# A change to a kernel

A Trainium2 kernel in raw Bass. Each change is traced through the code before it is run; then its result is given, and at the end why.

## The inputs

From the reference program:

~~~python
D_MODEL = 1024
BATCH = 1
SEQ = 256
DEPTH = 2
MIX_A = 512
SGU_GROUPS = 4
SGU_DG = MIX_A // SGU_GROUPS
CHUNK = 128
N_Q_HEADS = 8
N_KV_HEADS = 2
HEAD_DIM = 64
GQ = N_Q_HEADS // N_KV_HEADS
MIX_B = N_Q_HEADS * HEAD_DIM
MIX_WIDTH = MIX_A + MIX_B
WINDOW = 128
BLOCK = 128
N_BUCKETS = 32
MAX_DISTANCE = 128
D_FF = 2816
IN_COLS = 2 * MIX_A + MIX_B + 2 * N_KV_HEADS * HEAD_DIM
EPS = 1e-6
NEG_INF = -1e30
kernel_name = "hybrid_sgu_swa_macaron_encoder"
_drawn_inputs = setup_inputs
def setup_inputs(seed: int = 0) -> dict:
    key = jax.random.key(seed)
    ks = jax.random.split(key, 20)
    f = jnp.float32
    nrm = lambda k, shape, scale: jax.random.normal(k, shape, f) * scale
    gain = lambda k, shape: 1.0 + 0.05 * jax.random.normal(k, shape, f)
    return {
        "x": jax.random.normal(ks[0], (BATCH, SEQ, D_MODEL), f),
        "ffn1_norm": gain(ks[1], (DEPTH, D_MODEL)),
        "ffn1_w_in": nrm(ks[2], (DEPTH, D_MODEL, 2 * D_FF), D_MODEL ** -0.5),
        "ffn1_w_out": nrm(ks[3], (DEPTH, D_FF, D_MODEL), D_FF ** -0.5),
        "mix_norm": gain(ks[4], (DEPTH, D_MODEL)),
        "w_mix_in": nrm(ks[5], (DEPTH, D_MODEL, IN_COLS), D_MODEL ** -0.5),
        "sgu_norm": gain(ks[6], (DEPTH, MIX_A)),
        "sgu_w": nrm(ks[7], (DEPTH, SGU_GROUPS, CHUNK, CHUNK), 0.5 * CHUNK ** -0.5),
        "sgu_b": gain(ks[8], (DEPTH, SGU_GROUPS, CHUNK)),
        "q_norm": gain(ks[9], (DEPTH, HEAD_DIM)),
        "k_norm": gain(ks[10], (DEPTH, HEAD_DIM)),
        "sink": nrm(ks[11], (DEPTH, N_Q_HEADS), 0.5),
        "rel_bias": nrm(ks[12], (N_BUCKETS, N_Q_HEADS), 0.5),
        "w_mix_out": nrm(ks[13], (DEPTH, MIX_WIDTH, D_MODEL), MIX_WIDTH ** -0.5),
        "ffn2_norm": gain(ks[14], (DEPTH, D_MODEL)),
        "ffn2_w_in": nrm(ks[15], (DEPTH, D_MODEL, 2 * D_FF), D_MODEL ** -0.5),
        "ffn2_w_out": nrm(ks[16], (DEPTH, D_FF, D_MODEL), D_FF ** -0.5),
    }
def setup_inputs(seed=0):
    import zlib
    import numpy as np
    out = dict(_drawn_inputs(seed))
    spreads = {}
    factors = {'sgu_norm': 3.929, 'q_norm': 8.0, 'k_norm': 8.0, 'sink': 8.0}
    for name, (base, spread) in spreads.items():
        noise = np.random.default_rng([zlib.crc32(name.encode()), seed]).standard_normal(out[name].shape)
        drawn = base * np.exp(spread * noise) if base else spread * noise
        out[name] = __import__('jax').numpy.asarray(drawn.astype(out[name].dtype))
    for name, factor in factors.items():
        out[name] = (out[name] * factor).astype(out[name].dtype)
    return out
~~~

## The kernel

This version passes the check below. Parts that the changes do not touch are left out, as marked.

~~~python
from contextlib import ExitStack
import numpy as np
import concourse.bass as bass
from concourse import mybir
F32 = mybir.dt.float32
F32R = mybir.dt.float32r
BF16 = mybir.dt.bfloat16
ACT = mybir.ActivationFunctionType
ALU = mybir.AluOpType
AX_X = mybir.AxisListType.X
P = 128
EPS = 1e-6
# ... lines 13 to 41 left out
def by_tokens(v):
    return v.rearrange("p k (i n) -> p k i n", n=32)
def by_channel(v):
    return v.rearrange("p (i k n) -> p k i n", i=4, n=32)
# ... lines 46 to 54 left out
FILLS = ["k0", "k1", "q0", "q1", "p0a", "p0b", "p1a", "p1b", "p2a", "p2b", "p3a", "p3b"]
ROW_HALVES = (slice(0, 64), slice(64, 128))
# ... lines 57 to 61 left out
def encoder(nc, x, ffn1_norm, ffn1_w_in, ffn1_w_out, mix_norm, w_mix_in, sgu_norm, sgu_w, sgu_b,
            q_norm, k_norm, sink, rel_bias, w_mix_out, ffn2_norm, ffn2_w_in, ffn2_w_out, out):
    _, S, D = x.shape
    DEPTH = ffn1_w_in.shape[0]
    DFF = ffn1_w_out.shape[1]
    NCH = DFF // FC
    MIX_A = sgu_norm.shape[1]
    NG = sgu_w.shape[1]
    HD = q_norm.shape[1]
    NH = sink.shape[1]
    KT = D // P
    assert S == 2 * P and NCH == 11 and D == 1024 and MIX_A == 512 and NH == 8 and HD == 64 and NG == 4
    w_in = [w.rearrange("l (k p) n -> l p k n", p=P) for w in (ffn1_w_in, ffn2_w_in)]
    w_out = [w.rearrange("l (k p) n -> l p k n", p=P) for w in (ffn1_w_out, ffn2_w_out)]
    mix_in = w_mix_in.rearrange("l (k p) n -> l p k n", p=P)
    mix_out = w_mix_out.rearrange("l (k p) n -> l p k n", p=P)
    x_tiles = x.rearrange("b (t p) d -> (b t) p d", p=P)
# ... lines 79 to 84 stand in the diff
    with ExitStack() as ctx:
        def sb(name, shape, dt=F32):
            return ctx.enter_context(nc.sbuf_tensor(name, shape, dt))
        def bank(name):
            return ctx.enter_context(nc.psum_tensor(name, [P, 512], F32))
        def sem(name):
            return ctx.enter_context(nc.semaphore(name))
# ... lines 92 to 94 left out
        xs = sb("xs", [P, 2, D])
        xT = sb("xT", [P, KT, 2, S], F32R)
        xT_hi, xT_lo = xT[:, :, 0, :], xT[:, :, 1, :]
        hT_hi = sb("hT_hi", [P, 2, 2, S], F32R)
        hT_lo = sb("hT_lo", [P, 2, 2, S], F32R)
        small = sb("small", [P, 4, FC])
        gate, h = small[:, 0:2, :], small[:, 2:4, :]
        pT = small[:, :, :].rearrange("p (a b) n -> p a (b n)", a=2)
# ... lines 103 to 109 stand in the diff
        kd = sb("kd", [P, 2, 2, P])
        qT_hi = sb("qT_hi", [P, 2, 4, P], F32R)
        kT_hi = sb("kT_hi", [P, 2, S], F32R)
# ... lines 113 to 125 left out
        gcur = sb("gcur", [P, 3 * KT + 2 + NG])
        G_Q, G_K, G_B = 3 * KT, 3 * KT + 1, 3 * KT + 2
# ... lines 128 to 143 left out
        TR = [bank("TR0"), bank("TR1")]
# ... lines 145 to 180 left out
        half_sum = sem("half_sum")
        quarter_sum = sem("quarter_sum")
# ... lines 183 to 188 stand in the diff
        ms_done = sem("ms_done")
        inv_done = sem("inv_done")
# ... lines 191 to 220 left out
        def n_unit(L, p, j=0):
            return L * LAYER_UNITS + j * 6 + (nth(p) + 1)
        def n_used(L, p, j=0):
            return L * LAYER_UNITS + j * 6 + (SLOTS + nth(p) + 1)
        def n_slot_free(L, p, j=0):
# ... lines 226 to 228 left out
        def n_raw_free(L, p, j=0):
# ... lines 230 to 233 left out
        def n_loaded(L, p, j=0):
            k = p // RAW - (1 if p > EMPTY and p % RAW == EMPTY % RAW else 0)
            return L * (32 * RAW_UNITS[p % RAW]) + j * 64 + 32 * (k + 1)
        def n_ffn(L, f, c, t, j=0):
            return L * (4 * NCH) + j * 4 + (2 * NCH * f + 2 * c + t + 1)
        def n_gu(L, f, c, j=0):
            return L * (2 * NCH) + j * 2 + (NCH * f + c + 1)
        def n_turned(L, f, c, j=0):
            return L * (2 * (NCH - 2)) + j * 2 + ((NCH - 2) * f + c)
        def n_hT(L, f, c, t):
# ... lines 244 to 249 stand in the diff
            return L * 6 + (2 * q + t + 1)
        def n_of(L, names, name):
# ... lines 252 to 254 left out
        def _(sp):
            def load(L, p, parts, j=0):
                sp.wait_ge(lo_ready, n_raw_free(L, p, j))
                sp.sem_inc(turns_sp, 1)
                dst = raw[:, p % RAW, :]
                for d, s in parts(dst):
                    sp.dma_start(d, s).then_inc(unit_loaded[p % RAW], 16)
            def load_in(L, f, c, u, j=0):
                def parts(dst):
                    d = dst.rearrange("p (k g n) -> p k g n", k=4, g=2)
                    for g in range(2):
                        cols = bass.ds(j * (2 * FC) + (g * DFF + c * FC), FC)
                        yield d[:, :, g, :], w_in[f][bass.ds(L, 1), :, 4 * u:4 * u + 4, cols][0]
                load(L, pos_in(f, c, u), parts, j)
            def load_first(L, u, parts=(0, 1)):
                if 0 in parts:
                    sp.wait_ge(lo_ready, n_raw_free(L, u))
                    sp.sem_inc(turns_sp, 1)
                d = raw[:, u, :].rearrange("p (k g n) -> p k g n", k=4, g=2)
                for part in parts:
                    landed, ks = (first_loaded, unit_loaded)[part][u], slice(2 * part, 2 * part + 2)
                    for g in range(2):
                        sp.dma_start(d[:, ks, g, :], w_in[0][L, :, 4 * u + 2 * part:4 * u + 2 * part + 2,
                                                             g * DFF:g * DFF + FC]).then_inc(landed, 16)
            def load_out(L, f, c, j=0):
                def parts(dst):
                    for kk in range(2):
                        yield (dst[:, kk * D:(kk + 1) * D],
                               w_out[f][bass.ds(L, 1), :, bass.ds(j * 4 + (2 * c + kk), 1), :][0, :, 0, :])
                load(L, pos_out(f, c), parts, j)
            def load_mix(L, p, col, width, k0):
                def parts(dst):
                    n = UNIT // width // 2
                    d = dst.rearrange("p (k n) -> p k n", n=width)
                    for i in range(2):
                        yield (d[:, i * n:(i + 1) * n, :],
                               mix_in[bass.ds(L, 1), :, k0 + i * n:k0 + (i + 1) * n, col:col + width][0])
                load(L, p, parts)
            def load_mix_out(L, i):
                def parts(dst):
                    for kk in range(2):
                        yield dst[:, kk * D:(kk + 1) * D], mix_out[bass.ds(L, 1), :, OUT_TILES[i] + kk, :][0]
                load(L, POS_OUT + i, parts)
            def store_a(L, t):
                sp.wait_ge(a_turned, L * 2 + (t + 1))
                sp.dma_start(a_rows[L, t], qs[:, t, :]).then_inc(a_stored, 16)
            def load_a(L, t):
                sp.wait_ge(a_stored, L * 32 + 16 * (t + 1))
                for j in range(4):
                    src = bass.AP(a_rows.tensor, (2 * L + t) * P * MIX_A + j * P,
                                  [[MIX_A, 32], [32 * MIX_A, 4], [1, P]])
                    sp.dma_start(gv[32 * j:32 * j + 32, t, :].rearrange("p (i n) -> p i n", i=4), src
                                 ).then_inc(a_loaded[t], 16)
            def store_h(L, f, c, j=0):
                sp.wait_ge(h_turned, n_turned(L, f, c, j))
                sp.dma_start(h_rows, h_turns).then_inc(h_stored, 16)
            def load_h(L, f, c, j=0):
                sp.wait_ge(h_stored, 16 * n_turned(L, f, c, j))
                for g in range(4):
# ... lines 314 to 319 stand in the diff
                    load_in(L, f, c + 1, 1, j)
                    if c >= 2:
                        store_h(L, f, c - 1, j)
# ... lines 323 to 328 stand in the diff
                    store_h(L, f, 1)
                    load_in(L, f, 3, 1)
                    load_h(L, f, 1)
                    load_out(L, f, 2)
                    chunk(3)
                    with sp.Fori(0, 3) as j:
                        chunk(4, j)
                        chunk(5, j)
                else:
                    with sp.Fori(0, 4) as j:
# ... lines 339 to 341 left out
                if after is not None:
                    after()
                store_h(L, f, 9)
                load_h(L, f, 9)
            sp.dma_start(xs[:, 0, :], x_tiles[0]).then_inc(x_loaded[0], 16)
            load_first(0, 0)
            load_first(0, 1, (0,))
            sp.dma_start(xs[:, 1, :], x_tiles[1]).then_inc(x_loaded[1], 16)
            load_first(0, 1, (1,))
            for L in range(DEPTH):
# ... lines 352 to 367 left out
            for t, half in ((0, 0), (0, 1), (1, 0)):
                sp.wait_ge(x_new, n_x_new(DEPTH - 1, 2, t, half))
                cols = slice(half * 512, (half + 1) * 512)
                sp.dma_start(out_tiles[t][:, cols], xs[:, t, cols]).then_inc(stored, 16)
            sp.wait_ge(x_new, n_x_new(DEPTH - 1, 2, 1, 1))
            sp.dma_start(out_tiles[1][:, 512:768], xs[:, 1, 512:768]).then_inc(stored, 16)
            sp.wait_ge(stored, 80)
        @block.gpsimd
        def _(pool):
# ... lines 377 to 391 left out
            def inverse_rms(L, q, t):
                pool.wait_ge(ms_done, n_inv(L, q, t))
                rsqrt(L, inv[:, t:t + 1], ms[:, t:t + 1], mean[:, 30 + t:31 + t], D, 1).then_inc(inv_done, 1)
# ... lines 395 to 401 left out
            for r0, v in ((16, mix_norm), (32, ffn2_norm)):
                pool.dma_start(rows[r0:r0 + 2 * KT, :], v.rearrange("l (k p) -> (l k) p", p=P)).then_inc(rows_loaded, 16)
            for r0, v in ((48, q_norm), (50, k_norm)):
                pool.dma_start(rows[r0:r0 + 2, :].rearrange("l (a d) -> l a d", a=2),
                               v.unsqueeze(1).to_broadcast([DEPTH, 2, HD])).then_inc(head_rows_loaded, 16)
# ... lines 407 to 415 left out
            pool.dma_start(bias_rows, brow.unsqueeze(1).to_broadcast([NH, COPIES, RELS])).then_inc(bias_stored, 16)
            for i in range(P // COPIES):
                pool.wait_ge(units_used, n_used(0, BIAS_AFTER + 3 * i))
                pool.wait_ge(bias_stored, 16)
                src = bass.AP(bias_rows.tensor, P - 1 - COPIES * i, [[RELS - 1, COPIES], [COPIES * RELS, NH], [1, 3 * P]])
                pool.dma_start(bias[COPIES * i:COPIES * (i + 1), :, :], src).then_inc(bias_loaded, 16)
            for L in range(DEPTH):
# ... lines 423 to 427 left out
                pool.dma_start(sgain[:, :], sgu_norm[bass.ds(L, 1), :].partition_broadcast(P)[:, 0, :]).then_inc(mix_params, 16)
                pool.dma_start(sinks[:, :], sink[bass.ds(L, 1), :].partition_broadcast(P)[:, 0, :]).then_inc(mix_params, 16)
# ... lines 430 to 443 left out
        def _(act):
            def split(L, p, j=0):
                act.wait_ge(unit_loaded[p % RAW], n_loaded(L, p, j))
                act.wait_ge(units_used, n_slot_free(L, p, j))
                act.activation(w_hi[:, p % SLOTS, :], raw[:, p % RAW, :], ACT.Copy).then_inc(hi_ready, 1)
            def split_first(L, p):
                act.wait_ge(first_loaded[p], 32 * (L + 1))
                act.wait_ge(units_used, n_slot_free(L, p))
                act.activation(w_hi[:, p, 0:UNIT // 2], raw[:, p, 0:UNIT // 2], ACT.Copy).then_inc(half_hi, 1)
            def split_rest(L, p):
                act.wait_ge(unit_loaded[p], n_loaded(L, p))
                act.activation(w_hi[:, p, UNIT // 2:], raw[:, p, UNIT // 2:], ACT.Copy).then_inc(hi_ready, 1)
            def silu(L, f, c, t, j=0):
                if t == 0:
                    act.wait_ge(gu_ready, n_gu(L, f, c, j))
                else:
                    act.wait_ge(units_used, n_used(L, pos_in(f, c, 1), j))
                if c == 0:
                    act.wait_ge(inv_done, n_inv(L, 2 * f, t))
                act.activation(gate[:, t, :], GU[c % 2][t][:, 0:FC], ACT.Silu, scale=inv[:, t:t + 1]).then_inc(silu_done, 1)
            def take_hT(L, f, c, t):
                act.wait_ge(hT_psum, n_hT(L, f, c, t))
                act.activation(hT_hi[:, 0, :, t * P:(t + 1) * P],
                               HT[c][t][:, 0:FC].rearrange("p (k n) -> p k n", k=2), ACT.Copy).then_inc(hT_hi_done, 1)
            def round_h(L, f, c, j=0):
                act.wait_ge(h_loaded, 64 * n_turned(L, f, c, j))
                for kk in range(2):
                    act.activation(h_as_tokens(hT_hi[:, c % 2, kk, :]), h_as_loaded(h_cols, kk), ACT.Copy
                                   ).then_inc(hT_hi_done, 1)
            def sum_squares(L, ph, t):
                if ph < 0:
                    act.wait_ge(x_loaded[t], 16)
                else:
                    act.wait_ge(x_new, n_x_new(L, ph, t, 1))
# ... lines 478 to 483 stand in the diff
                    act.activation(xT_hi[:, 4 * half:4 * half + 4, t * P:(t + 1) * P],
                                   xg[:, half, :].rearrange("p (k n) -> p k n", k=4), ACT.Copy).then_inc(xT_hi_done, 1)
            def ffn(L, f, after):
                def chunk(c, j=0):
# ... lines 488 to 490 left out
                    split(L, pos_in(f, c + 1, 1), j)
                    silu(L, f, c, 0, j)
# ... lines 493 to 505 stand in the diff
                take_hT(L, f, 0, 1)
                chunk(1)
# ... lines 508 to 512 left out
                silu(L, f, 10, 0)
                if after is not None:
                    split(L, after[0])
                elif L < DEPTH - 1:
# ... lines 517 to 519 left out
                if after is not None:
                    split(L, after[1])
                elif L < DEPTH - 1:
                    split_first(L + 1, 1)
                    split_rest(L + 1, 1)
                silu(L, f, 10, 1)
                take_hT(L, f, 10, 1)
                if after is None and L == DEPTH - 1:
                    act.wait_ge(x_new, n_x_new(L, 2, 1, 1) + 1)
                    act.dma_start(out_tiles[1][:, 768:1024], xs[:, 1, 768:1024]).then_inc(stored, 16)
                    return
                sum_squares(L, 2 * f, 0)
                if after is None:
                    if L < DEPTH - 1:
                        take_xT(L, 3, 0)
# ... lines 535 to 541 stand in the diff
                    act.wait_ge(proj_ready, n_of(L, PROJ, name[:-1]))
                else:
                    last = {"KV": POS_KV, "Q": POS_Q + 1, "V": POS_V + 1, "U": POS_U + 1}[name[:-1]]
# ... lines 545 to 560 left out
            def evacuate(L, name, dst, width=512, scale=1.0):
                n = FILLS.index(name)
                act.wait_ge(tr_filled, n_of(L, FILLS, name))
                src = TR[n % 2][:, 0:width]
                if len(dst.shape) == 3:
                    src = src.rearrange("p (k n) -> p k n", k=dst.shape[1])
                act.activation(dst, src, ACT.Copy, scale=scale).then_inc(tr_act, 1)
            def take_o(L, t):
                act.wait_ge(pv_ready, L * 4 + (2 * t + 2))
                act.activation(xT_hi[:, 4:8, t * P:(t + 1) * P], PV[:, :].rearrange("p (k n) -> p k n", k=4),
                               ACT.Copy).then_inc(o_hi_done, 1)
            def take_a(L, t):
                act.wait_ge(a_loaded[t], (L + 1) * 64)
                act.activation(by_tokens(xT_hi[:, 0:4, t * P:(t + 1) * P]), by_channel(gv[:, t, :]),
                               ACT.Copy).then_inc(a_hi_done, 1)
            def exps(L, r):
                t, half = divmod(r, 2)
                act.wait_ge(scores_biased, L * 4 + (r + 1))
                for i in range(4):
                    c = t * NH + 4 * half + i
                    act.activation(sc[:, r % 2, i, :], sc[:, r % 2, i, :], ACT.Exp, bias=nmx[:, c:c + 1],
# ... lines 582 to 584 left out
            act.dma_start(rows[0:2 * KT, :], ffn1_norm.rearrange("l (k p) -> (l k) p", p=P)).then_inc(gain_loaded, 16)
            take_xT(0, 0, 0, (0,))
            split_first(0, 0)
            take_xT(0, 0, 0, (1,))
            split_rest(0, 0)
# ... lines 590 to 597 stand in the diff
                take(L, "KV0", kv[:, 0, :], ACT.Copy, 4 * HD)
                take_squares(L, "K0", 2 * HD)
                split(L, POS_V)
                split(L, POS_V + 1)
                take(L, "KV1", kv[:, 1, :], ACT.Copy, 4 * HD)
                take_squares(L, "K1", 2 * HD)
                split(L, POS_U)
                take(L, "Q0", qs[:, 0, :], ACT.Copy, MIX_A)
                take_squares(L, "Q0", MIX_A)
                evacuate(L, "k0", kT_hi[:, :, 0:P], 2 * P, gcur[:, G_K:G_K + 1])
                evacuate(L, "k1", kT_hi[:, :, P:2 * P], 2 * P, gcur[:, G_K:G_K + 1])
                evacuate(L, "q0", qT_hi[:, 0, :, :], 512, gcur[:, G_Q:G_Q + 1])
                take(L, "Q1", qs[:, 1, :], ACT.Copy, MIX_A)
# ... lines 611 to 613 left out
                evacuate(L, "q1", qT_hi[:, 1, :, :], 512, gcur[:, G_Q:G_Q + 1])
# ... lines 615 to 634 left out
                split(L, FFN_BASE[1])
                take_a(L, 1)
# ... lines 637 to 644 stand in the diff
            steps = 0
            def step(ins):
# ... lines 647 to 650 left out
            def split(L, p, j=0):
                dve.wait_ge(hi_ready, n_unit(L, p, j))
                dve.tensor_tensor(w_lo[:, p % SLOTS, :], raw[:, p % RAW, :], w_hi[:, p % SLOTS, :].bitcast(F32),
                                  ALU.subtract).then_inc(lo_ready, 1)
            def split_first(L, p):
                dve.wait_ge(half_hi, L * 2 + (p + 1))
                dve.tensor_tensor(w_lo[:, p, 0:UNIT // 2], raw[:, p, 0:UNIT // 2], w_hi[:, p, 0:UNIT // 2].bitcast(F32),
                                  ALU.subtract).then_inc(half_lo, 1)
            def split_rest(L, p):
                dve.wait_ge(hi_ready, n_unit(L, p))
                dve.tensor_tensor(w_lo[:, p, UNIT // 2:], raw[:, p, UNIT // 2:], w_hi[:, p, UNIT // 2:].bitcast(F32),
                                  ALU.subtract).then_inc(lo_ready, 1)
            def multiply(L, f, c, t, j=0):
                dve.wait_ge(silu_done, n_ffn(L, f, c, t, j))
                up, silu_ = GU[c % 2][t][:, FC:2 * FC], gate[:, t, :]
                if c in (0, 10):
                    dve.scalar_tensor_tensor(out=h[:, t, :], in0=up, scalar=0.5, in1=silu_, op0=ALU.mult, op1=ALU.mult
                                             ).then_inc(h_done, 1)
                    return
                for kk in range(2):
                    to = h_blocks.rearrange("p (g t k n) -> p t k g n", g=4, t=2, k=2)[:, t, kk, :, :]
                    last = dve.scalar_tensor_tensor(out=to, in0=up[:, kk * P:(kk + 1) * P].rearrange("p (g n) -> p g n", g=4),
                                                    scalar=0.5,
                                                    in1=silu_[:, kk * P:(kk + 1) * P].rearrange("p (g n) -> p g n", g=4),
                                                    op0=ALU.mult, op1=ALU.mult)
                last.then_inc(h_done, 1)
# ... lines 677 to 679 left out
            def rest_h(L, f, c, j=0):
                for kk in range(2):
                    dve.wait_ge(hT_hi_done, n_ffn(L, f, c, kk, j))
                    dve.tensor_tensor(h_as_tokens(hT_lo[:, c % 2, kk, :]), h_as_loaded(h_cols, kk),
                                      h_as_tokens(hT_hi[:, c % 2, kk, :]).bitcast(F32), ALU.subtract).then_inc(hT_lo_done, 1)
            def take_hT(L, f, c, t):
                dve.wait_ge(hT_hi_done, n_ffn(L, f, c, t))
                cols = slice(t * P, (t + 1) * P)
                dve.tensor_tensor(hT_lo[:, 0, :, cols], HT[c][t][:, 0:FC].rearrange("p (k n) -> p k n", k=2),
                                  hT_hi[:, 0, :, cols].bitcast(F32), ALU.subtract).then_inc(hT_lo_done, 1)
            def residual(L, ph, t):
                if t == 0:
                    dve.wait_ge(acc_ready, L * 3 + (ph + 1))
                elif ph == 1:
                    dve.wait_ge(units_used, n_used(L, POS_OUT + 3))
                else:
                    if ph == 2 and L == DEPTH - 1:
                        dve.wait_ge(units_used, n_used(L, pos_out(1, 9)))
                        xq = xs[:, 1, 768:1024]
                        dve.scalar_tensor_tensor(out=xq, in0=acc[1][1][:, 256:512], scalar=inv[:, 1:2], in1=xq,
                                                 op0=ALU.mult, op1=ALU.add).then_inc(part_added, 1)
                        dve.wait_ge(part_added, 1)
                    dve.wait_ge(half_sum, L * 2 + (ph // 2 + 1))
                for half in range(2):
                    if t == 1 and half == 1 and ph == 2 and L == DEPTH - 1:
                        for q in range(2):
# ... lines 706 to 710 left out
                            dve.scalar_tensor_tensor(out=xq, in0=(acc[1][1], U[0])[q][:, 0:256],
                                                     scalar=inv[:, 1:2], in1=xq,
                                                     op0=ALU.mult, op1=ALU.add).then_inc(x_new, 1)
                        return
                    if t == 1 and half == 1 and ph != 1:
                        dve.wait_ge(units_used, n_used(L, pos_out(ph // 2, 10)))
                        dve.sem_inc(turns_dve, 1)
# ... lines 718 to 726 stand in the diff
                dve.tensor_tensor(xg[:, half, :].rearrange("p (k n) -> p k n", k=4),
                                  TR[half][:, :].rearrange("p (k n) -> p k n", k=4), gain, ALU.mult).then_inc(xg_done, 1)
            def take_xT_lo(L, q, t, half):
                dve.wait_ge(xT_hi_done, n_tran(L, q, t, half))
                ks, cols = slice(4 * half, 4 * half + 4), slice(t * P, (t + 1) * P)
                dve.tensor_tensor(xT_lo[:, ks, cols], xg[:, half, :].rearrange("p (k n) -> p k n", k=4),
                                  xT_hi[:, ks, cols].bitcast(F32), ALU.subtract).then_inc(xT_lo_done, 1)
            def take_xT(L, q, t):
                for half in range(2):
                    take_xg(L, q, t, half)
                for half in range(2):
                    take_xT_lo(L, q, t, half)
            def layer_gains(L):
                for c, src in ((0, 2 * KT), (KT, 4 * KT), (2 * KT, KT)):
                    dve.tensor_copy(gcur[:, c:c + KT], gall[:, bass.ds(L * KT + src, KT)])
                dve.tensor_scalar(gcur[:, G_Q:G_Q + 1], gall[:, bass.ds(L + 48, 1)], float(HD) ** -0.5, None, ALU.mult)
                dve.tensor_copy(gcur[:, G_K:G_K + 1], gall[:, bass.ds(L + 50, 1)])
                step(dve.tensor_copy(gcur[:, G_B:G_B + NG], gall[:, bass.ds(L * NG + 52, NG)]))
            def ffn(L, f, after):
                def chunk(c, j=0):
# ... lines 747 to 749 left out
                    if L == 0 and f == 0 and c == 1:
                        dve.wait_ge(rows_T, 2)
                        step(dve.tensor_copy(gall[:, 2 * KT:NROW], C0[:, 2 * KT:NROW]))
                        dve.sem_inc(gain_taken, 1)
                    split(L, pos_in(f, c + 1, 1), j)
                    multiply(L, f, c, 0, j)
                    multiply(L, f, c, 1, j)
# ... lines 757 to 768 stand in the diff
                take_hT(L, f, 0, 1)
                chunk(1)
                with dve.Fori(0, 4) as j:
# ... lines 772 to 777 left out
                multiply(L, f, 10, 0)
                if after is not None:
                    split(L, after[0])
                elif L < DEPTH - 1:
# ... lines 782 to 784 left out
                multiply(L, f, 10, 1)
                if after is not None:
                    split(L, after[1])
                elif L < DEPTH - 1:
# ... lines 789 to 792 left out
                if after is None:
                    if L < DEPTH - 1:
                        take_xT(L, 3, 0)
                else:
                    take_xT(L, 1, 0)
# ... lines 798 to 811 left out
            def scale_q(L, t):
                dve.wait_ge(rstd_done, n_of(L, NORMED, f"Q{t}"))
                qv = qs[:, t, :].rearrange("p (h d) -> p h d", h=NH)
                dve.tensor_tensor(qv, qv, rstd[:, 4 + 8 * t:12 + 8 * t].unsqueeze(2).to_broadcast([P, NH, HD]),
                                  ALU.mult).then_inc(q_normed, 1)
# ... lines 817 to 824 left out
            def biased(L, r):
# ... lines 826 to 838 left out
                dve.tensor_tensor(sd[:, c:c + 4], sinks[:, 4 * half:4 * half + 4], mx[:, c:c + 4],
                                  ALU.subtract).then_inc(scores_biased, 1)
# ... lines 841 to 861 left out
            def take_o_lo(L, t):
                dve.wait_ge(o_hi_done, L * 2 + (t + 1))
                cols = slice(t * P, (t + 1) * P)
                dve.tensor_tensor(xT_lo[:, 4:8, cols], PV[:, :].rearrange("p (k n) -> p k n", k=4),
                                  xT_hi[:, 4:8, cols].bitcast(F32), ALU.subtract).then_inc(o_lo_done, 1)
            def gated(L, t):
                dve.wait_ge(sg_ready, L * 2 + (t + 1))
                dve.wait_ge(proj_taken, n_of(L, TAKEN, f"U{t}"))
                for g in range(NG):
                    cols = slice(g * P, (g + 1) * P)
                    last = dve.scalar_tensor_tensor(out=gv[:, t, :].rearrange("p (j g n) -> p g j n", j=4, g=NG)[:, g, :, :],
                                                    in0=SG[:, cols].rearrange("p (j n) -> p j n", j=4),
                                                    scalar=gcur[:, G_B + g:G_B + g + 1],
                                                    in1=qs[:, t, cols].rearrange("p (j n) -> p j n", j=4),
                                                    op0=ALU.add, op1=ALU.mult)
# ... lines 877 to 879 left out
            def take_a_lo(L, t):
                dve.wait_ge(a_hi_done, L * 2 + (t + 1))
                cols = slice(t * P, (t + 1) * P)
                dve.tensor_tensor(by_tokens(xT_lo[:, 0:4, cols]), by_channel(gv[:, t, :]),
                                  by_tokens(xT_hi[:, 0:4, cols]).bitcast(F32), ALU.subtract).then_inc(a_lo_done, 1)
            dve.sem_inc(x_new, 4)
# ... lines 886 to 888 left out
            step(dve.tensor_copy(gall[:, 0:2 * KT], C0[:, 0:2 * KT]))
            step(dve.tensor_copy(gcur[:, 2 * KT:3 * KT], gall[:, 0:KT]))
# ... lines 891 to 894 left out
            split_first(0, 0)
            split_rest(0, 0)
# ... lines 897 to 904 stand in the diff
                sum_of(L, "K0", 0, 2, HD)
                scale_k(L, 0)
# ... lines 907 to 910 left out
                evacuate_lo(L, "k0", kT_lo[:, 0, :, :], kT_hi[:, :, 0:P], gcur[:, G_K:G_K + 1])
                scale_q(L, 0)
                evacuate_lo(L, "k1", kT_lo[:, 1, :, :], kT_hi[:, :, P:2 * P], gcur[:, G_K:G_K + 1])
                split(L, POS_V + 1)
                evacuate_lo(L, "q0", qT_lo[:, 0, :, :], qT_hi[:, 0, :, :], gcur[:, G_Q:G_Q + 1])
# ... lines 916 to 924 left out
                evacuate_lo(L, "q1", qT_lo[:, 1, :, :], qT_hi[:, 1, :, :], gcur[:, G_Q:G_Q + 1])
# ... lines 926 to 951 left out
                take_a_lo(L, 1)
                residual(L, 1, 0)
# ... lines 954 to 960 stand in the diff
            def split_ready(L, p, j=0):
                pe.wait_ge(lo_ready, L * LAYER_UNITS + j * 6 + (RAW + nth(p) + 1))
# ... lines 963 to 969 left out
            def project(L, p, t, u, dst, width, j=0):
# ... lines 971 to 975 left out
                for kk in range(n):
# ... lines 977 to 979 left out
                    last = products([dst], xT_hi[:, k, t * P:(t + 1) * P], xT_lo[:, k, t * P:(t + 1) * P], p % SLOTS,
                                    [slice(kk * width, (kk + 1) * width)], k == 0, k == KT - 1)
# ... lines 982 to 984 left out
            def sum_out(L, p, t, lhs_hi, lhs_lo, start, stop, j=0):
                split_ready(L, p, j)
                for kk in range(2):
                    last = products([acc[t][0][:, :], acc[t][1][:, :]], lhs_hi(kk), lhs_lo(kk), p % SLOTS,
                                    [slice(kk * D + n * 512, kk * D + (n + 1) * 512) for n in range(2)],
# ... lines 990 to 993 left out
            def transpose_x(L, q, t):
                for half in range(2):
                    for i in range(4):
                        k = 4 * half + i
                        last = pe.transpose(TR[half][:, i * P:(i + 1) * P], xs[:, t, k * P:(k + 1) * P], ident[:, :])
                    last.then_inc(xT_psum, 1)
            def enter_first():
# ... lines 1001 to 1018 left out
                pe.wait_ge(xT_hi_done, n_tran(0, 0, 0, 0))
                high_high(0, (0, 1))
                pe.wait_ge(xT_lo_done, n_tran(0, 0, 0, 0))
# ... lines 1022 to 1030 left out
                pe.wait_ge(xg_done, n_tran(0, 0, 0, 1))
                transpose_x(0, 0, 1)
                pe.wait_ge(half_hi, 2)
                pe.wait_ge(xT_hi_done, n_tran(0, 0, 0, 1))
                high_high(0, (4, 5))
                pe.wait_ge(xT_lo_done, n_tran(0, 0, 0, 1))
# ... lines 1037 to 1039 left out
                for u in range(2):
                    ks = range(4 * u, 4 * u + 4)
                    pe.wait_ge(xT_hi_done, n_tran(0, 0, 1, u))
                    high_high(1, ks)
                    high_low(1, ks)
                    pe.wait_ge(xT_lo_done, n_tran(0, 0, 1, u))
                    low_high(1, ks, True).then_inc(units_used, 1)
# ... lines 1047 to 1052 left out
            def last_columns():
                L, slot = DEPTH - 1, pos_out(1, 10) % SLOTS
                for q, to in enumerate((acc[1][1][:, 0:256], U[0][:, 0:256])):
                    if q == 0:
                        pe.wait_ge(part_added, 1)
                    for kk in range(2):
                        c = slice(kk * D + 512 + 256 * q, kk * D + 768 + 256 * q)
# ... lines 1060 to 1064 left out
            def ffn(L, f):
                def enter(c, t, u, j=0):
                    last = project(L, pos_in(f, c, u), t, u, GU[c % 2][t][:, :], 2 * FC, j)
                    if t == 0 and u == 1:
                        last.then_inc(gu_ready, 1)
                def enter_entry(t, u):
                    pe.wait_ge(xT_lo_done, n_tran(L, 2 * f, t, u))
                    enter(0, t, u)
# ... lines 1073 to 1077 left out
                def leave(c, t, j=0, stop=False):
                    pe.wait_ge(hT_lo_done, n_ffn(L, f, c, t if c in (0, 10) else 1, j))
                    cols = slice(t * P, (t + 1) * P)
                    last = sum_out(L, pos_out(f, c), t, lambda kk: hT_hi[:, c % 2, kk, cols],
                                   lambda kk: hT_lo[:, c % 2, kk, cols], c == 0, stop or c == 10, j)
                    if t == 0 and c == 10:
                        last.then_inc(acc_ready, 1)
# ... lines 1085 to 1090 stand in the diff
                                other_rows()
                            enter(c, t, u, j)
                        if c == 1 and u == 0:
# ... lines 1094 to 1097 left out
                    leave(c - 1, 0, j)
                    leave(c - 1, 1, j)
                if L == 0 and f == 0:
# ... lines 1101 to 1110 stand in the diff
                with pe.Fori(0, 4) as j:
                    chunk(2, j)
                    chunk(3, j)
                pe.wait_ge(h_done, n_ffn(L, f, 8, 1))
                enter(10, 0, 0)
                enter(10, 0, 1)
                enter(10, 1, 0)
                transpose_h(10, 0)
                enter(10, 1, 1)
# ... lines 1120 to 1122 left out
                leave(9, 1, 0, f == 1 and L == DEPTH - 1)
                pe.wait_ge(x_new, n_x_new(L, 2 * f, 0, 1))
                pe.wait_ge(hT_lo_done, n_ffn(L, f, 10, 1))
                if f == 1:
                    if L < DEPTH - 1:
# ... lines 1128 to 1131 left out
                for n in range(2):
                    if n == 1 and f == 1 and L == DEPTH - 1:
                        last_columns()
                        break
                    for kk in range(2):
                        last = products([acc[1][n][:, :]], hT_hi[:, 0, kk, P:2 * P], hT_lo[:, 0, kk, P:2 * P],
                                        pos_out(f, 10) % SLOTS, [slice(kk * D + n * 512, kk * D + (n + 1) * 512)],
                                        False, kk == 1, f == 1 and L == DEPTH - 1)
                    last.then_inc(half_sum if n == 0 else units_used, 1)
            def fill(L, name, blocks):
                n = FILLS.index(name)
                if n >= 2:
                    before = FILLS[n - 2]
                    if before in BY_DVE:
                        pe.wait_ge(tr_dve, n_of(L, BY_DVE, before))
                    else:
                        pe.wait_ge(tr_act, n_of(L, BY_ACT, before))
                else:
                    pe.wait_ge(xg_done, n_tran(L, 1, 1, n))
# ... lines 1151 to 1165 left out
            def probs_T(L, r):
# ... lines 1167 to 1169 left out
                for before in FILLS[first - 2:first]:
                    if before in BY_DVE:
                        pe.wait_ge(tr_dve, n_of(L, BY_DVE, before))
                    else:
                        pe.wait_ge(tr_act, n_of(L, BY_ACT, before))
# ... lines 1175 to 1221 left out
            pe.transpose(C0[:, 0:2 * KT], rows[0:2 * KT, :], ident[0:2 * KT, 0:2 * KT]).then_inc(rows_T, 1)
# ... lines 1223 to 1226 left out
            for L in range(DEPTH):
                ffn(L, 0)
                pe.wait_ge(xT_lo_done, n_tran(L, 1, 0, 1))
                project(L, POS_KV, 0, 0, U[0][:, 0:4 * HD], 4 * HD).then_inc(proj_ready, 1)
                pe.wait_ge(x_new, n_x_new(L, 0, 1, 1))
                pe.wait_ge(xg_done, n_tran(L, 1, 0, 1))
                transpose_x(L, 1, 1)
                project(L, POS_Q, 0, 0, C0[:, :], MIX_A)
                pe.wait_ge(xT_lo_done, n_tran(L, 1, 1, 1))
# ... lines 1236 to 1287 left out
                pe.wait_ge(x_new, n_x_new(L, 1, 0, 1))
# ... lines 1289 to 1308 left out
~~~

## The check

Each version is built for the chip and then run in the instruction-level simulator with its race detector on. The run must end, and the outputs must be finite and agree with the reference within bounds. A version can fail by a data race, a semaphore race, a deadlock, NaN or inf, wrong values, a read of memory that it has not written, or a refusal by the build. The simulator fills memory that was never written with NaN and refuses most reads of bytes that still belong to an earlier tile.

## Change 1, to the kernel above

~~~diff
--- before.py
+++ after.py
@@ -79,6 +79,7 @@
     out_tiles = out.rearrange("b (t p) d -> (b t) p d", p=P)
     RELS = 2 * S - 1
     COPIES = 16
+    x_rows = nc.dram_tensor("x_rows", (2, P, D // 2), F32, kind="Internal").ap()
     h_rows = nc.dram_tensor("h_rows", (P, 2 * FC), F32, kind="Internal").ap()
     a_rows = nc.dram_tensor("a_rows", (DEPTH, 2, P, MIX_A), F32, kind="Internal").ap()
     bias_rows = nc.dram_tensor("bias_rows", (NH, COPIES, RELS), F32, kind="Internal").ap()
@@ -103,7 +104,7 @@
         p_all = pT.rearrange("p a (c n) -> p (a c) n", n=P)
         p_halves = [p_all[:, :, rows_] for rows_ in ROW_HALVES]
         sc = sb("sc", [P, 2, 4, S])
-        xg = sc[:, 0, :, :].rearrange("p (a b) n -> p a (b n)", a=2)
+        xg, x_turns = [sc[:, i, :, :].rearrange("p (a b) n -> p a (b n)", a=2) for i in range(2)]
         bias = sb("bias", [P, NH, 3 * P])
         qs = sb("qs", [P, 2, MIX_A])
         kv = sb("kv", [P, 2, 4 * HD])
@@ -183,6 +184,9 @@
         part_added = sem("part_added")
         x_new = sem("x_new")
         xT_psum = sem("xT_psum")
+        x_turned = sem("x_turned")
+        x_stored = [sem("x_stored0"), sem("x_stored1")]
+        x_back = [sem("x_back0"), sem("x_back1")]
         xg_done = sem("xg_done")
         xT_hi_done = sem("xT_hi_done")
         xT_lo_done = sem("xT_lo_done")
@@ -244,6 +248,11 @@
             return L * 8 + (4 * f + (2 if c == 10 else 0) + t + 1)
         def n_tran(L, q, t, half):
             return L * 12 + (4 * q + 2 * t + half + 1)
+        def n_xT_psum(L, q, t, half):
+            before = {(0, 0): 0, (0, 1): 4, (0, 2): 8, (0, 3): 10, (1, 1): 12, (1, 2): 16}
+            return before[L, q] + 2 * t + half + 1
+        def n_trip(L, q):
+            return 2 * L + q - 2
         def n_x_new(L, ph, t, half):
             return L * 12 + (4 * (ph + 1) + 2 * t + half + 1)
         def n_inv(L, q, t):
@@ -314,6 +323,16 @@
                     src = bass.AP(h_rows.tensor, g * P, [[2 * FC, 32], [32 * 2 * FC, 4], [1, P]])
                     sp.dma_start(h_cols[32 * g:32 * g + 32, :].rearrange("p (i n) -> p i n", i=4), src
                                  ).then_inc(h_loaded, 16)
+            def trip_of_x(n):
+                for half in range(2):
+                    sp.wait_ge(x_turned, 2 * n + half + 1)
+                    sp.dma_start(x_rows[half], x_turns[:, half, :]).then_inc(x_stored[half], 16)
+                for half in range(2):
+                    sp.wait_ge(x_stored[half], 16 * (n + 1))
+                    for g in range(4):
+                        src = bass.AP(x_rows.tensor, half * P * 512 + g * P, [[512, 32], [32 * 512, 4], [1, P]])
+                        sp.dma_start(xg[32 * g:32 * g + 32, half, :].rearrange("p (i n) -> p i n", i=4), src
+                                     ).then_inc(x_back[half], 16)
             def ffn_weights(L, f, after):
                 def chunk(c, j=0):
                     load_in(L, f, c + 1, 0, j)
@@ -323,6 +342,8 @@
                         load_h(L, f, c - 1, j)
                     load_out(L, f, c, j)
                 chunk(0)
+                if L > 0 or f > 0:
+                    trip_of_x(n_trip(*((L, 2) if f == 1 else (L - 1, 3))))
                 chunk(1)
                 if L == 0 and f == 0:
                     load_in(L, f, 3, 0)
@@ -478,6 +499,12 @@
                 if ph >= 0 or t == 1:
                     act.wait_ge(ms_done, n_inv(L, ph + 1, t) - 1)
                 act.activation(sq[:, :].bitcast(BF16), xs[:, t, :], ACT.Square, accum_out=ms[:, t:t + 1]).then_inc(ms_done, 1)
+            def take_xT_back(L, q):
+                for half in range(2):
+                    act.wait_ge(xg_done, n_tran(L, q, 1, half))
+                    ks = slice(4 * half, 4 * half + 4)
+                    act.activation(by_tokens(xT_hi[:, ks, P:2 * P]), by_channel(xg[:, half, :]), ACT.Copy
+                                   ).then_inc(xT_hi_done, 1)
             def take_xT(L, q, t, halves=(0, 1)):
                 for half in halves:
                     act.wait_ge(xg_done, n_tran(L, q, t, half))
@@ -493,13 +520,19 @@
                     silu(L, f, c, 1, j)
                     split(L, pos_out(f, c), j)
                 split(L, pos_in(f, 1, 0))
-                silu(L, f, 0, 0)
                 if L == 0 and f == 0:
+                    silu(L, f, 0, 0)
                     sum_squares(0, -1, 1)
                     silu(L, f, 0, 1)
                     split(L, pos_in(f, 1, 1))
                 else:
+                    if f == 1:
+                        sum_squares(L, 1, 1)
+                    else:
+                        sum_squares(L - 1, 2, 1)
                     split(L, pos_in(f, 1, 1))
+                    silu(L, f, 0, 0)
+                    take_xT_back(L, 2 * f)
                     silu(L, f, 0, 1)
                 split(L, pos_out(f, 0))
                 take_hT(L, f, 0, 0)
@@ -535,7 +568,8 @@
                 else:
                     take_xT(L, 1, 0)
                     split(L, after[2])
-                sum_squares(L, 2 * f, 1)
+                if after is not None:
+                    sum_squares(L, 2 * f, 1)
             def take(L, name, dst, func, width):
                 t = int(name[-1])
                 if t == 0:
@@ -590,8 +624,8 @@
             split_first(0, 1)
             sum_squares(0, -1, 0)
             for L in range(DEPTH):
-                take_xT(L, 0, 1)
                 if L == 0:
+                    take_xT(0, 0, 1)
                     split_rest(0, 1)
                 ffn(L, 0, [POS_KV, POS_Q, POS_Q + 1])
                 take_xT(L, 1, 1)
@@ -637,8 +671,6 @@
                 split(L, FFN_BASE[1] + 1)
                 sum_squares(L, 1, 0)
                 take_xT(L, 2, 0)
-                sum_squares(L, 1, 1)
-                take_xT(L, 2, 1)
                 ffn(L, 1, None)
         @block.vector
         def _(dve):
@@ -718,9 +750,25 @@
                     xh = xs[:, t, half * 512:(half + 1) * 512]
                     dve.scalar_tensor_tensor(out=xh, in0=acc[t][half][:, :], scalar=1.0 if ph == 1 else inv[:, t:t + 1], in1=xh,
                                              op0=ALU.mult, op1=ALU.add).then_inc(x_new, 1)
+                    if t == 1 and (ph == 1 or (ph == 2 and L < DEPTH - 1)):
+                        dve.wait_ge(x_new, n_x_new(L, ph, 1, half))
+                        dve.transpose(x_turns[:, half, :].rearrange("p (g k n) -> p g k n", g=4, k=4),
+                                      xh.rearrange("p (k g n) -> p g k n", g=4, k=4)).then_inc(x_turned, 1)
+            def take_xT_back(L, q):
+                g0 = {0: 2 * KT, 2: KT}[q]
+                for half in range(2):
+                    dve.wait_ge(x_back[half], 64 * (n_trip(L, q) + 1))
+                    blocks = xg[:, half, :].rearrange("p (i k n) -> p i k n", i=4, k=4)
+                    gain = gcur[:, g0 + 4 * half:g0 + 4 * half + 4].unsqueeze(1).unsqueeze(3).to_broadcast([P, 4, 4, 32])
+                    dve.tensor_tensor(blocks, blocks, gain, ALU.mult).then_inc(xg_done, 1)
+                for half in range(2):
+                    dve.wait_ge(xT_hi_done, n_tran(L, q, 1, half))
+                    ks = slice(4 * half, 4 * half + 4)
+                    dve.tensor_tensor(by_tokens(xT_lo[:, ks, P:2 * P]), by_channel(xg[:, half, :]),
+                                      by_tokens(xT_hi[:, ks, P:2 * P]).bitcast(F32), ALU.subtract).then_inc(xT_lo_done, 1)
             def take_xg(L, q, t, half):
                 g0 = {0: 2 * KT, 1: 0, 2: KT, 3: 2 * KT}[q]
-                dve.wait_ge(xT_psum, n_tran(L, q, t, half))
+                dve.wait_ge(xT_psum, n_xT_psum(L, q, t, half))
                 if t == 1:
                     dve.wait_ge(xT_lo_done, n_tran(L, q, 0, half))
                 gain = gcur[:, g0 + 4 * half:g0 + 4 * half + 4].unsqueeze(2).to_broadcast([P, 4, P])
@@ -757,12 +805,14 @@
                     turn_h(L, f, c, j)
                     split(L, pos_out(f, c), j)
                 split(L, pos_in(f, 1, 0))
-                multiply(L, f, 0, 0)
                 if L == 0 and f == 0:
+                    multiply(L, f, 0, 0)
                     multiply(L, f, 0, 1)
                     split(L, pos_in(f, 1, 1))
                 else:
                     split(L, pos_in(f, 1, 1))
+                    take_xT_back(L, 2 * f)
+                    multiply(L, f, 0, 0)
                     multiply(L, f, 0, 1)
                 split(L, pos_out(f, 0))
                 take_hT(L, f, 0, 0)
@@ -897,8 +947,8 @@
             take_xT_lo(0, 0, 0, 1)
             split_first(0, 1)
             for L in range(DEPTH):
-                take_xT(L, 0, 1)
                 if L == 0:
+                    take_xT(0, 0, 1)
                     split_rest(0, 1)
                 ffn(L, 0, [POS_KV, POS_Q, POS_Q + 1])
                 take_xT(L, 1, 1)
@@ -954,7 +1004,6 @@
                 split(L, FFN_BASE[1] + 1)
                 take_xT(L, 2, 0)
                 residual(L, 1, 1)
-                take_xT(L, 2, 1)
                 ffn(L, 1, None)
         @block.tensor
         def _(pe):
@@ -1085,6 +1134,8 @@
                 def chunk(c, j=0):
                     for u in range(2):
                         for t in range(2):
+                            if c == 1 and t == 0 and (L > 0 or f > 0):
+                                continue
                             if c >= 2 and u == 0:
                                 pe.wait_ge(h_done, n_ffn(L, f, c - 2, t, j))
                             if L == 0 and f == 0 and c == 1 and u == 1 and t == 1:
@@ -1101,10 +1152,9 @@
                     enter_first()
                 else:
                     enter_entry(0, 0)
-                    pe.wait_ge(x_new, n_x_new(L, 2 * f - 1, 1, 1))
-                    pe.wait_ge(xg_done, n_tran(L, 2 * f, 0, 1))
-                    transpose_x(L, 2 * f, 1)
                     enter_entry(0, 1)
+                    enter(1, 0, 0)
+                    enter(1, 0, 1)
                     enter_entry(1, 0)
                     enter_entry(1, 1)
                 chunk(1)
~~~

### Trace

1. Hunks in order.
- New DRAM `x_rows` (2,128,512).
- `x_turns` is `sc[:, 1]`, next to `xg` on `sc[:, 0]`.
- Five semaphores: `x_turned`, `x_stored[2]`, `x_back[2]`.
- Counters `n_xT_psum` and `n_trip`.
- SP gets `trip_of_x`, called between `chunk(0)` and `chunk(1)` of every ffn but the first.
- ACT gets `take_xT_back`; `sum_squares(...,1)` moves into the next ffn; `silu(0,0)` moves later.
- DVE `residual` for t=1 adds transposes; DVE gets `take_xT_back`; `multiply(0,0)` moves later; `take_xg` waits on `n_xT_psum`.
- The t=1 calls of `take_xT` for q=2 and for q=0 of L=1 go.
- PE drops `transpose_x(L, 2f, 1)` and two waits, and enters chunk 1's t=0 early.

2. Layout of the trip. The transpose turns 32×32 blocks, as the Trainium skill's Vector engine page says of this engine. Input `xh` is viewed (g,k,n) at column 128k+32g+n. Partition 32I+a of `x_turns` then holds, at 128g+32k+b, channel 128k+32g+a of token 32I+b. The load for g reads `x_rows[half]` row 32i+a, columns 128g to 128g+127, into `xg[32g+a, half, i, :]`. So partition p holds channel 128k+p of token 32i+b at 128i+32k+b. `by_channel` and `by_tokens` read exactly (i k n) and (i n). The gain is indexed by k with `unsqueeze(1).unsqueeze(3)`, from 2KT for q=0 and KT for q=2. The layout is right.

3. `n_xT_psum`. PE makes 4 increments for q=0 of L=0, 4 for q=1, 2 for q=2 and 2 for q=3, then 4 for (1,1). Starts are 0, 4, 8, 10, 12, 16, which equal the table.

4. Does the store of `x_turns` meet earlier users of `sc[:, 1]`? `residual(L,1,1)` waits `units_used` for `POS_OUT + 3`, behind all of the attention on PE. The second trip's transposes follow the DVE's own waits on `x_back`, and SP issues those loads after `wait_ge(x_stored[half], 16 * (n + 1))`. The buffer and `x_rows` are reused in order.

5. Is `xg` free when the DMA writes it? The t=0 reads are by ACT, awaited by DVE through `xT_hi_done`, and by DVE's `take_xT_lo`, which stands in program order before `residual(...,1)`, whose transposes raise `x_turned`. The printed code already lets a last instruction's increment stand for earlier ones of its engine (`last.then_inc(h_done, 1)`). Write-after-read closes there.

6. PE's early `enter(1,0,0)` writes GU[1][0]. The bank assignments are left out. If it shares a TR bank, the last TR reads are `take_xg` of t=0, and `enter_entry(0,1)` waits `xT_lo_done` at `n_tran(L,2f,0,1)`, later than those reads. In `chunk(1)` the `continue` drops only t=0; `gu_ready` still goes up in order 0, 1.

7. Could early entry deadlock on slots? PE needs the split of `pos_in(f,1,1)`, so its slot must be free before `enter_entry(1,0)` retires the first unit. `j * 6` with static `p % SLOTS` makes SLOTS divide 6; its value is left out. With 6, the slot belongs to a unit of the previous phase, already used. With 3 it would belong to the first unit, and PE would wait on itself. The defining line is not printed, so no finding rests on this.

8. SP: `chunk(0)` loads units base+2 to base+4, then the trip waits on `x_turned`, raised by the residual whose weights came earlier. ACT and DVE need only `pos_in(f,1,1)` and earlier to reach it. ACT's `sum_squares(L,1,1)` waits `x_new` from that same residual. No cycle in this part.

9. Trip numbers on both sides. SP calls `trip_of_x(n_trip(*((L, 2) if f == 1 else (L - 1, 3))))`, and `n_trip` returns `2 * L + q - 2`.
- L=0, f=1: n = 0.
- L=1, f=0: n_trip(0,3) = 1.
- L=1, f=1: n_trip(1,2) = 2.

DVE calls `take_xT_back(L, 2 * f)`, which waits `x_back[half] >= 64 * (n_trip(L, q) + 1)`.
- L=0, q=2: n = 0, so 64. Agrees.
- L=1, q=0: n = 2 + 0 - 2 = 0, so 64. SP's trip there is number 1, complete at 128.
- L=1, q=2: n = 2, so 192. Agrees.

At L=1, f=0 each `x_back[half]` already stands at 64 from trip 0, so the DVE wait passes at once.

10. Does anything else order DVE behind trip 1? Before it DVE runs `residual(0,2,1)` with the transposes, then `split(in(1,0))` and `split(in(1,1))`, which wait only on ACT's `hi_ready`. ACT's `sum_squares(0,2,1)` waits `x_new` and `ms_done`. None of these follows an `x_back` load. Then `tensor_tensor(blocks, blocks, gain, ALU.mult)` reads and writes `xg[:, half, :]` in place.

Meanwhile SP waits `x_turned` at 3 and 4, stores to DRAM, waits `x_stored` at 32, and issues four DMAs per half into the same `xg` bytes. Nothing orders those DMA writes against the DVE's access or ACT's following read in `take_xT_back`. The two `x_back` semaphores are the only completion signal. The DMA page of the Trainium skill gives a completion semaphore as the ordering a kernel author has, and here the awaited count is the previous trip's.

11. Consequence if unreported: DVE would scale the stale t=0 columns of q=3 again, so values would be wrong too. That lies behind the race in the same bytes.

12. Weighing: the trip-number disagreement occurs on every run with DEPTH = 2, because `x_back` must have reached 64 during L=0. DMA writes and DVE/ACT accesses of `xg` are then unordered in layer 1's first ffn. Slot deadlock stays an open possibility on unprinted lines, ranked lower. The forecast is a data race on `xg`.

Verdict before the run: it fails with a data race (chance of passing: 3 in 100).

### Result

The version failed with a data race.

~~~text
RaceCondition: Single-core race (core 0)
READ(sc) without proper synchronization with prior op WRITE(sc) that updates x_back0 to 80, but this READ only waited on x_back0 >= 64. The prior op is SDMA packets on HWDGE queue of SP (qSPDynamicHW) engines 0,1,2,3,4,5,6,7,8,9,10,11,12,13,14,15 (#286 on engine 0).
Prior Instruction I-541 :  SP DMACopy wait:S[x_stored0]>=32 out=[dt.float32@sc_set:[[2048, 32], [128, 4], [1, 128]]] in=[dt.float32@x_rows_set:[[512, 32], [16384, 4], [1, 128]]] queue=qSPDynamicHW mode=Copy oob_is_err=True cce_op=AluOpType.bypass single_packet=False ant_dge_precooked=True  update:S[x_back0]+=16
Current Instruction I-2558 : DVE TensorTensor wait:S[x_back0]>=64 out=[dt.float32@sc_set:[[2048, 128], [1, 512]]] in=[dt.float32@sc_set:[[2048, 128], [1, 512]], dt.float32@gcur_set+16:[[30, 128], [0, 4], [1, 4], [0, 32]]] op=AluOpType.mult  update:S[xg_done]++1
~~~

## Trying a fix

Step 9 found this fault: `take_xT_back(1, 0)` gets trip 0 and waits for 64, while the write that takes `x_back0` to 80 follows `x_stored0` at 32, hence trip 1. Both sides need one numbering, 0, 1, 2, keyed by the receiving phase.

~~~diff
--- before.py
+++ after.py
@@ -253,5 +253,5 @@
             return before[L, q] + 2 * t + half + 1
         def n_trip(L, q):
-            return 2 * L + q - 2
+            return 2 * L + q // 2 - 1
         def n_x_new(L, ph, t, half):
             return L * 12 + (4 * (ph + 1) + 2 * t + half + 1)
@@ -344,5 +344,5 @@
                 chunk(0)
                 if L > 0 or f > 0:
-                    trip_of_x(n_trip(*((L, 2) if f == 1 else (L - 1, 3))))
+                    trip_of_x(n_trip(L, 2 * f))
                 chunk(1)
                 if L == 0 and f == 0:
~~~

SP and DVE now both derive 0, 1 and 2 from `n_trip(L, 2 * f)`, so the DVE waits for 64, 128 and 192, and SP's own waits keep their values. The message comes from layer 1, so layer 0's second ffn had already got past the early entry, which speaks against the slot deadlock. A wrong `xT_psum` count or a hidden conflict later in layer 1 remains possible, but weighs little. Chance of passing: 87 in 100.

The patched version passed the check.

The run confirms the common numbering: the patch cures the fault, since the DVE now waits for the full count of the trip that SP issued. It adds no order beyond that, and the early entry and the trips all stay. The guess in the forecast about a slot deadlock is settled for the simulator only; the patched version was not run on a chip. The two hunks were tested only together.

## Why change 1 failed

The deciding rule is on the DMA page of the Trainium skill: what orders a reader behind a DMA is its completion semaphore at the full count. Before the change no DMA wrote `xg`: PE's `transpose_x` filled PSUM, and `take_xg` waited on `xT_psum` at `n_tran`. A chip would be harmed too: the multiply could take stale or half-landed data, and a late load could overwrite its result.

The trace in hindsight. The trace's forecast was right, and step 9 decided it; step 10 rightly found no other order. Steps 6 and 7 rested on left-out lines, and both said so. The patched version keeps the early entry, so the slot deadlock that step 7 left open does not occur in the simulator. Step 11's wrong values were not run.

To carry over. When a change adds a DMA trip counted by a helper that issuer and consumer call with different arguments, evaluate both calls for every layer and phase, and compare the awaited total with the total after that trip.
